# A change to a kernel

A Trainium2 kernel in raw Bass. Each change is traced through the code before it is run; then its result is given, and at the end why.

## The inputs

From the reference program:

~~~python
D_MODEL = 1024
BATCH = 1
SEQ = 1024
DEPTH = 1
DEC_BATCH = 8
DEC_SEQ = 1
PAST_LEN = 8192
PAGE_SIZE = 128
D_MIX = D_MODEL
C_A = D_MIX // 2
C_B = D_MIX - C_A
HEAD_A = 64
H_A = C_A // HEAD_A
LORA_DECAY = 32
LORA_AAA = 32
LORA_GATE = 96
N_SHIFT = 3 * C_A + LORA_DECAY + LORA_AAA + LORA_GATE
N_IN = N_SHIFT + 2 * C_B
SPLIT_A = (C_A, 2 * C_A, 3 * C_A, 3 * C_A + LORA_DECAY, 3 * C_A + LORA_DECAY + LORA_AAA)
CONV_W = 4
LRU_BLOCKS = 8
LRU_BW = C_B // LRU_BLOCKS
LRU_C = 8.0
N_GROUPS = 4
EXP_PER_GROUP = 4
N_EXPERTS = N_GROUPS * EXP_PER_GROUP
TOP_K = 2
D_EXPERT = 256
ALPHA = (2 * DEPTH) ** 0.25
BETA = (8 * DEPTH) ** -0.25
LN_EPS = 1e-5
GN_EPS = 64e-5
kernel_name = "hymba_rwkv7_rglru_hmoe_deepnorm_step"
~~~

The reference program's inputs, by name, type and shape:

~~~text
x_prompt: float32 [1, 1024, 1024]
x_sample: float32 [8, 1, 1024]
c_prompt: float32 [1, 1024]
c_sample: float32 [8, 1024]
state_wkv: float32 [1, 8, 8, 64, 64]
state_shift: float32 [1, 8, 1024]
state_conv: float32 [1, 8, 3, 512]
state_lru: float32 [1, 8, 512]
w_ada: float32 [1, 1024, 6144]
b_ada: float32 [1, 6144]
w_in: float32 [1, 1024, 2720]
mu_shift: float32 [1, 1696]
w0: float32 [1, 512]
w_decay_up: float32 [1, 32, 512]
a0: float32 [1, 512]
w_a_up: float32 [1, 32, 512]
w_g_up: float32 [1, 96, 512]
k_k: float32 [1, 512]
k_a: float32 [1, 512]
r_k: float32 [1, 8, 64]
lnx_gain: float32 [1, 512]
lnx_bias: float32 [1, 512]
conv_w: float32 [1, 4, 512]
conv_b: float32 [1, 512]
w_rgate: float32 [1, 8, 64, 64]
b_rgate: float32 [1, 512]
w_igate: float32 [1, 8, 64, 64]
b_igate: float32 [1, 512]
lru_lambda: float32 [1, 512]
w_out: float32 [1, 1024, 1024]
ln1_gain: float32 [1, 1024]
ln1_bias: float32 [1, 1024]
w_router_group: float32 [1, 1024, 4]
b_router_group: float32 [1, 4]
w_router_expert: float32 [1, 1024, 16]
b_router_expert: float32 [1, 16]
w_exp_gate: float32 [1, 16, 1024, 256]
w_exp_up: float32 [1, 16, 1024, 256]
w_exp_down: float32 [1, 16, 256, 1024]
ln2_gain: float32 [1, 1024]
ln2_bias: float32 [1, 1024]
~~~

## The kernel

This version passes the check below. Parts that the changes do not touch are left out, as marked.

~~~python
from contextlib import ExitStack
import numpy as np
import concourse.bass as bass
from concourse import mybir
ALU = mybir.AluOpType
ACT = mybir.ActivationFunctionType
F32 = mybir.dt.float32
I32 = mybir.dt.int32
U32 = mybir.dt.uint32
AX_X = mybir.AxisListType.X
P = 128
D_MODEL = 1024
KC = D_MODEL // P
SEQ = 1024
DEC = 8
NTOK = SEQ + DEC
NCOL = NTOK + DEC
NJ = 4
HEAD = 64
# ... lines 20 to 26 left out
DECAY = float(np.exp(-0.5))
# ... lines 28 to 44 left out
def build(nc, x_all, c_t, shift_t, wkv0, conv0, lru0, state_conv, w_ada, b_ada, w_in, w_lo, prm, mu_lo,
          w_wa_up, w_g_up, w_rg, w_ig, w_out, ln_rows, w_rt, b_rt, w_gu, w_dn,
          y_all, wkvp_o, wkvs_o, shift_o, conv_o, convs_o, lru_o):
# ... lines 48 to 50 left out
    mod_scr = nc.dram_tensor("mod_scr", (4, 9, D_MODEL), F32, kind="Internal").ap()
    h2_scr = nc.dram_tensor("h2_scr", (NTOK, D_MODEL), F32, kind="Internal").ap()
    slot_scr = nc.dram_tensor("slot_scr", (STEPS * P, D_MODEL), F32, kind="Internal").ap()
    with ExitStack() as ctx:
        def sb(name, shape, stack=ctx):
            return stack.enter_context(nc.sbuf_tensor(name, shape, F32))
        def sem(name):
            return ctx.enter_context(nc.semaphore(name))
        ps = ctx.enter_context(nc.psum_tensor("ps", [P, 8, 512], F32))
        arena = ctx.enter_context(nc.sbuf_tensor("arena", [P, ARENA], F32))
        at = [0]
        def take(n):
            at[0] += n
            assert at[0] <= ARENA
            return arena[:, at[0] - n:at[0]]
        def v3(ap, a):
            return ap.rearrange("p (a b) -> p a b", a=a)
        hT = v3(take(KC * NCOL), KC)
        yT_at = at[0]
        yT = v3(take(KC * NTOK), KC)
        modT = v3(take(16 * 9), 16)
        ident = take(P)
        blk_ones = take(P)
# ... lines 74 to 77 left out
        before = take(P)
# ... lines 79 to 82 left out
        diff_s = take(DEC)
        tok_id = take(9)
        valid = take(9)
        par = v3(take(NPRM * NJ), NPRM)
        der = v3(take(12 * NJ), 12)
# ... lines 88 to 95 stand in the diff
        sd = take(1)
        rs = take(1)
        knorm = take(16)
        gnorm = take(8)
        psm = take(3 * NJ * DEC).rearrange("p (q j b) -> p q j b", q=3, j=NJ)
# ... lines 101 to 113 left out
        consts_ready = sem("consts_ready")
# ... lines 115 to 131 left out
        outs = sem("outs")
        def names(*ns):
            return {n: sem(n) for n in ns}
        h = names("up_mm", "gate_mm", "k_turns", "bonus_mm", "y_turns",
                  "ta_ready", "sq_ready", "nrm_ready", "exp_ready", "gates_tanh",
                  "lru_exp", "lru_mult", "kinv_ready", "conv_ready", "cum_ready", "q_ready",
# ... lines 138 to 144 stand in the diff
        state_out = sem("state_out")
        s_zero = sem("s_zero")
        SAMP = {}
        for who, steps in (("pe", ("s_up", "s_norm", "s_gates", "s_bonmm", "s_turn", "s_yturn", "s_mean", "s_var")),
# ... lines 149 to 225 left out
        class Grp:
            def __init__(self, g):
# ... lines 228 to 230 left out
                def take(n):
                    nonlocal o
                    o += n
                    return grpb[:, o - n:o]
# ... lines 235 to 238 left out
                self.zt = self.z_flat.rearrange("p (w a t) -> p w a t", w=2, a=2)
                self.vb = take(512)
                self.vtok = self.vb[:, 0:256].rearrange("p (a t) -> p a t", a=2)
                self.btok = self.vb[:, 256:512].rearrange("p (a t) -> p a t", a=2)
# ... lines 243 to 249 stand in the diff
            def bank(self, i):
                return ps[:, self.b + i, :]
        grp = [Grp(0), Grp(1)]
        def pinv(hf, g):
# ... lines 254 to 258 left out
        yT_flat = arena[:, yT_at:yT_at + KC * NTOK]
        ada0 = ([yT_flat[:, NMOD * i:NMOD * (i + 1)] for i in range(4)] +
                [work[:, 5 * D_MODEL + NMOD * i:5 * D_MODEL + NMOD * (i + 1)] for i in range(2)] +
# ... lines 262 to 264 left out
        ada = [yT_flat[:, NTOK * (1 + 4 * i):NTOK * (1 + 4 * i) + NMOD] for i in range(2)]
        brow = v3(yT_flat[:, NTOK + NMOD:NTOK + NMOD + 1024], 2)
        mrow = v3(yT_flat[:, 5 * NTOK + NMOD:5 * NTOK + NMOD + 1024], 2)
        xn = ([work[:, D_MODEL * i:D_MODEL * (i + 1)] for i in range(5)] +
              [grpb[:, GB + D_MODEL * i:GB + D_MODEL * (i + 1)] for i in range(4)])
# ... lines 270 to 272 left out
        x1 = v3(take(9 * D_MODEL), 9)
        rowb = v3(take(4 * D_MODEL), 4)
# ... lines 275 to 290 left out
        lnr = v3(take(4 * D_MODEL), 4)
        rows_at = at[0]
        rows_s = v3(take(4 * D_MODEL), 4)
        late = at[0]
        xr2 = v3(take(2 * D_MODEL), 2)
        n2 = v3(take(2 * D_MODEL), 2)
        h2t = v3(take(KC * P), KC)
        wout = v3(arena[:, 0:KC * D_MODEL], KC)
# ... lines 299 to 307 left out
        s_row = take(5 * HEAD).rearrange("p (q k) -> p q k", q=5)
# ... lines 309 to 335 left out
        V, A, T, G = nc.vector, nc.scalar, nc.tensor, nc.gpsimd
        HV = {**h, **g_, **samp}
# ... lines 338 to 345 left out
        def _(sp):
# ... lines 347 to 352 left out
            sp.dma_start(hT[:, :, NTOK:NCOL], shift_t).then_inc(ld_prev, 16)
# ... lines 354 to 390 left out
            sp.wait_ge(outs, 16 * 5)
            for k in range(KC):
                sp.dma_start(wout[:, k, :], w_out[k]).then_inc(ld_wout, 16)
            sp.wait_ge(HV["half_done"], 2 * NJ)
            sp.wait_ge(HV["y_out"], 4 * NJ)
# ... lines 396 to 408 left out
            for i, (r0, rt) in enumerate(TILES):
# ... lines 410 to 412 left out
                if i == 6:
                    sp.wait_ge(outs, 16 * 8)
# ... lines 415 to 434 left out
            for i, (r0, rt) in enumerate(TILES):
                sp.wait_ge(y_ready, i + 1)
                sp.dma_start(y_all[r0:r0 + rt, :], fz[i][0:rt]).then_inc(y_stored, 16)
            sp.wait_ge(y_stored, 16 * 9)
        @block.gpsimd
        def _(pool):
            def link(ins):
                chain_p.on(ins)
                pool.wait_ge(chain_p.sem, chain_p.n)
# ... lines 444 to 461 left out
            G.memset(eps[:, 0:1], LN_EPS).then_inc(consts_ready, 1)
            link(G.memset(ident, 1.0))
            G.affine_select(out=ident, in_=ident, compare_op=ALU.is_equal, fill=0.0, base=0, pattern=[[-1, P]],
                            channel_multiplier=1).then_inc(consts_ready, 1)
# ... lines 466 to 487 left out
            G.tensor_scalar(blk_mean, blk_ones, 1.0 / HEAD, None, ALU.mult).then_inc(consts_ready, 1)
            pool.wait_ge(ht_dve, 10)
            pool.wait_ge(ht_act, 10)
            pool.dma_start(shift_o, hT[:, :, SEQ - 1:NTOK]).then_inc(outs, 16)
            pool.dma_start(convs_o, state_conv[:, 1:3, :]).then_inc(outs, 16)
# ... lines 493 to 503 left out
            for j in range(NJ):
# ... lines 505 to 507 left out
                pool.dma_start(conv_o[j], prec[:, PAD + SEQ - 3:PAD + NTOK]).then_inc(outs, 16)
# ... lines 509 to 519 left out
            pool.wait_ge(HV["y_out"], 16)
            pool.dma_start(s_Sf, wkv0).then_inc(HV["s_rows"], 16)
            pool.dma_start(wkvp_o.rearrange("j p v -> p j v"), sfin).then_inc(outs, 16)
# ... lines 523 to 542 left out
            pool.wait_ge(outs, 16 * 7)
            pool.wait_ge(*SAMP["s_y"])
            pool.dma_start(wkvs_o, s_Sf).then_inc(outs, 16)
# ... lines 546 to 551 left out
            pool.wait_ge(outs, 16 * 8)
            pool.dma_start(lru_o, lru_last).then_inc(outs, 16)
# ... lines 554 to 580 left out
            pool.wait_ge(outs, 16 * 9)
        @block.tensor
        def _(pe):
# ... lines 584 to 590 left out
            pe.wait_ge(consts_ready, 2)
# ... lines 592 to 607 left out
            pe.wait_ge(consts_ready, 3)
# ... lines 609 to 642 left out
            for j in range(NJ):
# ... lines 644 to 650 left out
                def norms(c):
# ... lines 652 to 661 left out
                    if c == 1:
                        pe.wait_ge(HV["ta_ready"], 2 * j + 2)
                        pe.wait_ge(HV["sq_ready"], 2 * j + 2)
                        for n in range(8):
                            mm = T.matmul(bank[3][:, 2 * n:2 * n + 2], prep_bufs[n // 4][0][:, P * (n % 4):P * (n % 4) + P],
                                          one_head(blk_ones), start=True, stop=True)
                        mm.then_inc(HV["k_turns"], 1)
                def spread(c):
                    if c == 2:
                        pe.wait_ge(HV["kinv_ready"], j + 1)
                        for n in range(8):
                            for hh in range(2):
                                mm = T.matmul(bank[4 + 2 * (n // 4)][HEAD * hh:HEAD * hh + HEAD, P * (n % 4):P * (n % 4) + P],
                                              knorm[:, 2 * n + hh:2 * n + hh + 1].to_broadcast([P, HEAD]), ident,
                                              start=True, stop=True)
                        mm.then_inc(HV["k_turns"], 1)
                def diagonals(c):
                    if c == 0:
                        pe.wait_ge(HV["bb_ready"], j + 1)
                        for hf in range(2):
                            for n in range(4):
                                t_ = slice(P * n, P * n + P)
                                for hh in range(2):
                                    r = slice(HEAD * hh, HEAD * hh + HEAD)
                                    mm = T.matmul(bank[3 + 2 * hf + hh][:, t_], kept[hf][2][r, t_], kept[hf][0][r, t_],
# ... lines 687 to 689 left out
                def bonuses(c):
                    if c == 0:
                        for hf in range(2):
                            pe.wait_ge(HV["gates_tanh"], 2 * j + hf + 1)
                            pe.wait_ge(HV["rkp_ready"], 2 * j + hf + 1)
                            T.matmul(bank[3 + 2 * hf], blk_ones, kept[hf][7], start=True,
# ... lines 696 to 711 left out
                for hf in range(2):
                    it = 2 * j + hf
                    t0 = PAD + hf * HALF
                    AR0, AR1, bb, k2, Bh, Kh, eP, rkp = kept[hf]
                    AR = ARs[hf]
                    def heads():
                        for hh in range(2):
                            for a in range(2):
                                yield hh, a, slice(HEAD * hh, HEAD * hh + HEAD)
                    def stage(g, name, waits, products):
                        gi = 2 * it + g
                        for w in waits:
                            pe.wait_ge(HV[w], gi + 1)
                        for out, lhs, rhs in products:
                            mm = T.matmul(out, lhs, rhs, start=True, stop=True)
                        mm.then_inc(HV[name], 1)
                    def zunit(g, b):
                        return grp[g].bank(b).rearrange("p (w a h t) -> p w a h t", w=2, a=2, h=2)
                    def toks(g, a):
                        return slice(grp[g].c0 + P * a, grp[g].c0 + P * a + P)
                    def grams(m, n, g, src):
                        q = grp[g]
                        for hh, a, r in heads():
                            mm = T.matmul(q.bank(2 * n + hh)[:, 256 * a:256 * a + 256], src[r, toks(g, a)],
# ... lines 736 to 741 left out
                    else:
                        pe.wait_ge(HV["y_roots"], 2 * it)
                        grams(1, 0, 1, bb)
                        pe.wait_ge(HV["half_done"], it)
                    grams(hf, 1, 1, k2)
                    def turn(m, g):
                        q = grp[g]
# ... lines 749 to 751 left out
                        for a in range(2):
                            for b_, o, src in ((2, 0, AR0_[:, toks(g, a)]), (2, 256, Kh_[:, toks(g, a)]),
                                               (3, 0, pv[:, v0 + P * a:v0 + P * a + P]),
                                               (3, 256, Bh_[:, toks(g, a)])):
                                mm = T.transpose(q.bank(b_)[:, o + P * a:o + P * a + P], src, ident)
# ... lines 757 to 761 left out
                    for g in range(2):
                        q = grp[g]
                        stage(g, "akv_mm", ("tok_out",),
                              [(q.bank(3)[:, P * a + HEAD * hh:P * a + HEAD * hh + HEAD], q.ak[:, hh, a, 0, :],
                                q.vtok[:, a, HEAD * hh:HEAD * hh + HEAD]) for hh, a, r in heads()])
                    pe.wait_ge(p_in, 80 * (j + 1))
                    for g in range(2):
                        q = grp[g]
                        stage(g, "u_mm", ("dt_out", "akv_out"),
                              [(zunit(g, 0)[:, :, a, hh], pinv(hf, g)[:, hh, a], q.z[:, :, a, hh]) for hh, a, r in heads()])
                    for g in range(2):
                        q = grp[g]
                        stage(g, "w_mm", ("u_out",),
                              [(zunit(g, 1)[:, :, a, hh], q.dtg[:, hh, a, 0, :], q.u[:, :, a, hh]) for hh, a, r in heads()])
                    for g in range(2):
                        q = grp[g]
                        stage(g, "z_mm", ("w_out",),
                              [(zunit(g, 2)[:, :, a, hh], pinv(hf, g)[:, hh, a], q.z[:, :, a, hh]) for hh, a, r in heads()])
                    for g in range(2):
                        q = grp[g]
# ... lines 782 to 789 stand in the diff
                            T.matmul(q.bank(1)[r, P * a:P * a + P], q.z[:, 1, a, hh, :], q.dtg[:, hh, a, 1, :],
                                     start=(a == 0), stop=False, skip_group_check=True)
                            T.matmul(q.bank(1)[r, P * a:P * a + P], q.vtok[:, a, r], q.ak[:, hh, a, 1, :],
                                     start=False, stop=False, skip_group_check=True)
                    def state_step(g, n):
                        q = grp[g]
                        gi = 2 * it + g
# ... lines 797 to 819 stand in the diff
                        state_step(0, n)
                    state_step(1, 0)
                    pe.wait_ge(HV["y_out"], 2 * it + 1)
                    if hf == 0:
                        grams(1, 0, 0, kept[1][2])
                    elif j < NJ - 1:
                        keys_chunk(j + 1, 0)
                    state_step(1, 1)
                    state_step(1, 2)
                    if hf == 0:
                        grams(1, 1, 0, kept[1][3])
                    state_step(1, 3)
                    T.matmul(bank[6], g_up[:, js], pgd[:, t0:t0 + HALF], start=True, stop=True)
                    pe.wait_ge(HV["y_out"], 2 * it + 2)
                    T.matmul(bank[4], blk_mean, Y, start=True, stop=True).then_inc(HV["y_turns"], 1)
                    if hf and j < NJ - 1:
                        keys_chunk(j + 1, 1)
                    pe.wait_ge(HV["y_roots"], 2 * it + 1)
                    for n in range(4):
                        mm = T.matmul(bank[5][:, 2 * n:2 * n + 2], tmp[:, P * n:P * n + P], one_head(blk_mean),
                                      start=True, stop=True)
                    mm.then_inc(HV["y_turns"], 1)
# ... lines 842 to 845 left out
                    pe.wait_ge(HV["y_sums"], 2 * it + 2)
                    for n in range(4):
                        for hh in range(2):
                            mm = T.matmul(bank[7][HEAD * hh:HEAD * hh + HEAD, P * n:P * n + P],
                                          gnorm[:, 2 * n + hh:2 * n + hh + 1].to_broadcast([P, HEAD]), ident,
# ... lines 851 to 853 left out
            for b_, lhs, rhs in ((4, wa_up[0:32], pwa[0:32]), (5, wa_up[32:64], pwa[32:64]), (6, g_up, pgd)):
                for j in range(NJ):
                    mm = T.matmul(bank[b_][:, DEC * j:DEC * j + DEC], lhs[:, P * j:P * j + P],
                                  rhs[:, PAD + SEQ:PAD + NTOK], start=True, stop=True)
            mm.then_inc(SAMP["s_up"][0], 1)
            pe.wait_ge(*SAMP["s_sq"])
            T.matmul(bank[3][:, 0:SN], blk_ones, s_t.rearrange("p j b -> p (j b)"), start=True,
# ... lines 861 to 874 left out
            def turn_h2(i):
# ... lines 876 to 882 left out
                for k in range(KC):
                    mm = T.transpose(ps[:, 4 + k // 4, P * (k % 4):P * (k % 4) + rt],
                                     n2[0:rt, i % 2, P * k:P * k + P], ident[0:rt, 0:rt])
# ... lines 886 to 896 left out
            T.matmul(bank[5][:, 0:SN], blk_ones, s_t1.rearrange("p j b -> p (j b)"), start=True,
# ... lines 898 to 904 left out
            for i in range(1, 9):
                if i == 4:
                    pe.wait_ge(HV["s_yrow"], 16)
                    T.transpose(bank[7][:, 0:SN], s_yrow, ident[0:SN, 0:SN]).then_inc(SAMP["s_yturn"][0], 1)
# ... lines 909 to 929 left out
            for i in range(9):
                mm = T.matmul(bank[1][:, NEXP * (i + 1):NEXP * 10].rearrange("p (i e) -> p i e", e=NEXP), ones,
                              asg[:, i:i + 1, :].to_broadcast([P, 9 - i, NEXP]), start=(i == 0), stop=(i == 8),
                              skip_group_check=True)
# ... lines 934 to 1001 left out
        def _(act):
            def link(ins):
                chain_a.on(ins)
                act.wait_ge(chain_a.sem, chain_a.n)
# ... lines 1006 to 1016 left out
            act.wait_ge(consts_ready, 1)
            A.activation(der[:, D_TMP, :], der[:, D_TMP, :], ACT.Ln, bias=ones[:, 0:1]).then_inc(par_tanh, 1)
            def turned_out(i):
                r0, rt = TILES[i]
                act.wait_ge(xn_turned, i + 1)
                A.activation(hT[:, 4:8, r0:r0 + rt],
                             ps[:, 1 + 2 * (i % 3), :].rearrange("p (k t) -> p k t", k=4)[:, :, 0:rt],
                             ACT.Copy).then_inc(ht_act, 1)
# ... lines 1025 to 1035 left out
            for k in HT_ACT:
                last = A.activation(hT[:, k, 0:SEQ], hT[:, k, 0:SEQ], ACT.Identity, bias=modT[:, k, 0:1],
                                    scale=modT[:, 8 + k, 0:1])
            last.then_inc(ht_act, 1)
            def chunk_out(n, c, dst, gate=None):
                c0, w = COLS[c]
                act.wait_ge(win_mm, 3 * n + c + 1)
                if gate is None:
                    A.activation(dst[:, PAD + c0:PAD + c0 + w], ps[0:dst.shape[0], c, 0:w], ACT.Copy).then_inc(win_out, 1)
# ... lines 1045 to 1049 left out
            def project_out(n, dst, beside=None, gate=None):
                for c in range(3):
                    chunk_out(n, c, dst, gate)
                    u = 3 * n + c
                    if u in (KC - 1, 2 * KC - 1):
                        act.wait_ge(mod_mm, KC + u + 1)
                        A.activation(mrow[:, u // KC, :], ps[:, 7, :], ACT.Copy).then_inc(mod_out, 1)
# ... lines 1057 to 1061 left out
            A.activation(pwa[0:32, PAD:PAD + NTOK], pwa[0:32, PAD:PAD + NTOK], ACT.Tanh).then_inc(lora_tanh, 1)
            A.activation(pgd[:, PAD:PAD + NTOK], pgd[:, PAD:PAD + NTOK], ACT.Tanh, scale=0.5).then_inc(lora_tanh, 1)
            act.wait_ge(params_ready, 1)
            for j in range(NJ):
# ... lines 1066 to 1090 left out
                def diagonals_out(c):
                    if c == 0:
                        for n in range(4):
                            act.wait_ge(HV["gram_d"], 4 * j + n + 1)
                            A.activation(diag[:, 512 * n:512 * n + 512], ps[:, 3 + n, :], ACT.Copy).then_inc(HV["d_out"], 1)
                if j:
                    act.wait_ge(outs, 16 * (2 + j))
# ... lines 1098 to 1113 left out
                for hf in range(2):
                    it = 2 * j + hf
                    eP = kept[hf][6]
                    def out(g, name, wait, dst, src):
                        act.wait_ge(HV[wait], 2 * it + g + 1)
                        A.activation(dst, src, ACT.Copy).then_inc(HV[name], 1)
                    for g in range(2):
                        q = grp[g]
                        act.wait_ge(HV["turned"], 2 * it + g + 1)
                        A.activation(q.vb, q.bank(3), ACT.Copy)
                        A.activation(q.kflat, q.bank(2)[:, 256:512], ACT.Copy)
                        A.activation(q.z_flat[:, 0:256], q.bank(2)[:, 0:256], ACT.Copy).then_inc(HV["tok_out"], 1)
                    for g in range(2):
                        q = grp[g]
                        out(g, "akv_out", "akv_mm", q.z_flat[:, 256:512], q.bank(3)[:, 0:256])
                    for g in range(2):
                        out(g, "u_out", "u_mm", grp[g].u_flat, grp[g].bank(0))
# ... lines 1131 to 1138 stand in the diff
                    act.wait_ge(HV["y_sums"], 2 * it + 1)
                    A.activation(tmp, Y, ACT.Square).then_inc(HV["y_roots"], 1)
                    if hf and j < NJ - 1:
                        chunk_out(7 + 5 * j, 1, pk)
                    act.wait_ge(HV["y_turns"], 3 * it + 2)
# ... lines 1144 to 1146 left out
            def tile_act(dst, src, f, scale, bias):
                for j in range(NJ):
                    s_ = dcol(scale, j) if isinstance(scale, int) else scale
                    last = A.activation(dst[:, j, :], src(j), f, scale=s_, bias=dcol(bias, j))
                return last
# ... lines 1152 to 1156 left out
            A.activation(s_g, ps[:, 6, 0:SN].rearrange("p (j b) -> p j b", j=NJ), ACT.Copy).then_inc(SAMP["s_wa"][0], 1)
# ... lines 1158 to 1169 left out
            def h2t_copy(i):
# ... lines 1171 to 1174 left out
                for n in range(2):
                    last = A.activation(h2t[:, 4 * n:4 * n + 4, 0:rt],
                                        ps[:, 4 + n, :].rearrange("p (k t) -> p k t", k=4)[:, :, 0:rt], ACT.Copy)
                last.then_inc(h2t_out, 1)
# ... lines 1179 to 1198 left out
            def rows_copy(s, b):
                act.wait_ge(xg_turned, s + 1)
                A.activation(xgt[b].rearrange("p k t -> p (k t)"), ps[:, 0:2, :].rearrange("p b x -> p (b x)"),
                             ACT.Copy).then_inc(xgt_out, 1)
# ... lines 1203 to 1205 left out
            def hidden_copy(s, b):
                act.wait_ge(hid_turned, s + 1)
                A.activation(hidt[b].rearrange("p c t -> p (c t)"), ps[:, 4 + b, 0:DEXP], ACT.Copy).then_inc(hidt_out, 1)
# ... lines 1209 to 1233 left out
            for i, (r0, rt) in enumerate(TILES):
                for a in range(2):
                    last = A.activation(wdiag[i][:, P * a:P * a + P], ident, ACT.Identity, scale=rt_s[5 + a][:, i:i + 1])
                last.then_inc(y_first, 1)
# ... lines 1238 to 1244 left out
        def _(dve):
            def link(ins):
                chain_v.on(ins)
                dve.wait_ge(chain_v.sem, chain_v.n)
# ... lines 1249 to 1256 left out
            TT, TS, STT = V.tensor_tensor, V.tensor_scalar, V.scalar_tensor_tensor
            V.memset(csg, 0.0).then_inc(silu_ready, 1)
            dve.wait_ge(par_tanh, 1)
            link(STT(out=csg[:, :, 0:9], in0=csg[:, :, 0:9], scalar=1.0, in1=cs, op0=ALU.add, op1=ALU.mult))
            done(TS(csg[:, :, 0:9], csg[:, :, 0:9], 0.5, None, ALU.mult), silu_ready, 2)
            dve.wait_ge(ld_const, 16 * 9)
            dve.wait_ge(consts_ready, 1)
            link(TS(brow0[64:128], brow0[64:128], 1.0, None, ALU.add))
# ... lines 1265 to 1270 stand in the diff
            link(TS(der[:, D_ML, :], der[:, D_ML, :], 4.0, None, ALU.mult))
            done(TS(der[:, D_NML, :], der[:, D_ML, :], -1.0, None, ALU.mult), params_ready, 1)
            def moments(src, rt, s_, n):
                V.bn_stats(st[0:rt, 0, :], src[:, 0:512])
# ... lines 1275 to 1300 left out
            hs_ = hT[:, :, SEQ:NTOK]
            link(TT(hs_, hs_, modT[:, 8:16, 1:9], ALU.mult))
            TT(hs_, hs_, modT[:, 0:8, 1:9], ALU.add).then_inc(ht_dve, 1)
            def shift(b_, o, n, mu, rows=P):
                link(TT(tmp[0:rows, 0:n], b_[:, o - 1:o - 1 + n], b_[:, o:o + n], ALU.subtract))
                return STT(out=b_[:, o:o + n], in0=tmp[0:rows, 0:n], scalar=mu, in1=b_[:, o:o + n],
                           op0=ALU.mult, op1=ALU.add)
            S0, S1 = PAD + SEQ, PAD + NTOK
            dve.wait_ge(win_out, 6)
            for b_, mu, rows in ((pwa, mu_wa, 64), (pgd, mu_gd, 96)):
# ... lines 1311 to 1313 left out
                link(STT(out=b_[:, S0:S1], in0=tmp[0:rows, 0:DEC], scalar=mu, in1=b_[:, S0:S1], op0=ALU.mult,
# ... lines 1315 to 1318 left out
            for j in range(NJ):
                def shift_tile(q, b_, mu):
# ... lines 1321 to 1324 left out
                    for o, n, before_, d_ in parts:
                        dst = psm[:, q, j, :] if n == DEC else b_[:, o:o + n]
                        last = STT(out=dst, in0=d_, scalar=pcol(mu, j), in1=b_[:, o:o + n], op0=ALU.mult, op1=ALU.add)
                        if n == DEC:
                            return last
                        lag(last)
# ... lines 1331 to 1336 left out
                V.memset(S[:, 0, :], 0.0).then_inc(s_zero, 1)
# ... lines 1338 to 1399 left out
                for k in range(1, 31):
# ... lines 1401 to 1404 left out
                    last = TT(m[:, 0:k, k + 1:32], m[:, 0:k, k + 1:32], prod, ALU.add)
                    if k < 30:
                        link(last)
                last.then_inc(HV["solved"], 1)
# ... lines 1409 to 1417 left out
                for xc, tr, ti, t2, hs in lru_bufs:
                    STT(out=t2, in0=hs, scalar=1.0, in1=t2, op0=ALU.add, op1=ALU.mult).then_inc(HV["q_ready"], 1)
# ... lines 1420 to 1432 left out
                for n, (xc, tr, ti, t2, hs) in enumerate(lru_bufs):
                    y_ = yT[:, NJ + j, HALF * n:HALF * n + HALF]
                    last = TT(y_, hs, y_, ALU.mult)
                done(last, HV["prep_done"], j + 1)
                for hf in range(2):
                    it = 2 * j + hf
                    n1 = it + 1
                    AR0, AR1, bb, k2, Bh, Kh, eP, rkp = kept[hf]
                    def banks2(g, b_, w):
                        return ps[:, 4 * g + b_:4 * g + b_ + 2, 0:w]
                    def strict_b(gi):
                        q = grp[gi % 2]
                        dve.wait_ge(HV["gram_b"], gi + 1)
                        TT(q.dtg.rearrange("p h a w t -> p (h a) (w t)"),
                           banks2(gi % 2, 0, 512).rearrange("p b (a x) -> p (b a) x", a=2),
                           mask_dt.rearrange("p w t -> p (w t)").unsqueeze(1).to_broadcast([P, 4, 256]),
                           ALU.mult).then_inc(HV["dt_out"], 1)
                    def strict_k(gi):
                        q = grp[gi % 2]
                        dve.wait_ge(HV["gram_k"], gi + 1)
                        TT(q.ak.rearrange("p h a w t -> p (h a) (w t)"),
                           banks2(gi % 2, 2, 512).rearrange("p b (a x) -> p (b a) x", a=2),
                           mask_ak.rearrange("p w t -> p (w t)").unsqueeze(1).to_broadcast([P, 4, 256]),
                           ALU.mult).then_inc(HV["ak_out"], 1)
                    if hf == 0:
                        strict_b(2 * it)
                        strict_b(2 * it + 1)
                        strict_k(2 * it)
                    else:
                        strict_b(2 * it + 1)
                    strict_k(2 * it + 1)
                    for g in range(2):
                        dve.wait_ge(HV["w_mm"], 2 * it + g + 1)
                        TT(grp[g].z_flat, grp[g].z_flat, grp[g].bank(1), ALU.add).then_inc(HV["w_out"], 1)
                    def transitions(g):
                        q = grp[g]
# ... lines 1469 to 1485 stand in the diff
                    for n in range(1, 4):
                        next_state(0, n)
                    next_state(1, 0)
                    if hf == 0:
                        strict_b(2 * it + 2)
                    next_state(1, 1)
                    next_state(1, 2)
                    if hf == 0:
                        strict_k(2 * it + 2)
                    next_state(1, 3)
                    dve.wait_ge(HV["y_turns"], 3 * it + 1)
                    TT(Y, Y, ps[:, 4, :], ALU.subtract).then_inc(HV["y_sums"], 1)
                    if hf:
                        dve.wait_ge(state_out, 8 * (it + 1))
                        lag(V.tensor_copy(sfin[:, j, :], S[:, 0, :]))
                    dve.wait_ge(HV["y_roots"], 2 * it + 2)
                    V.reciprocal(gnorm, gnorm).then_inc(HV["y_sums"], 1)
                    parts = [slice(GRP * g, GRP * g + GRP) for g in range(2)]
                    dve.wait_ge(HV["y_turns"], 3 * it + 3)
# ... lines 1505 to 1512 left out
            def pb(q):
                return par[:, q, :].unsqueeze(2).to_broadcast([P, NJ, DEC])
# ... lines 1515 to 1531 left out
            link(TT(s_t, s_t, der[:, D_OKA, :].unsqueeze(2).to_broadcast([P, NJ, DEC]), ALU.add))
# ... lines 1533 to 1586 left out
            dve.wait_ge(outs, 16 * 7)
# ... lines 1588 to 1735 left out
            for i, (r0, rt) in enumerate(TILES):
# ... lines 1737 to 1742 left out
                for c_ in parts:
                    lag(STT(out=z_[:, c_], in0=x1[0:rt, i, c_], scalar=ALPHA, in1=z_[:, c_], op0=ALU.mult, op1=ALU.add))
# ... lines 1745 to 1750 left out
                chain_v.on(STT(out=z_, in0=z_, scalar=mv[0:rt, 0:1], in1=lnr[0:rt, 2, :], op0=ALU.subtract, op1=ALU.mult))
            scales(8)
def kernel(x_prompt, x_sample, c_prompt, c_sample, state_wkv, state_shift, state_conv, state_lru,
           w_ada, b_ada, w_in, mu_shift, w0, w_decay_up, a0, w_a_up, w_g_up, k_k, k_a, r_k,
           lnx_gain, lnx_bias, conv_w, conv_b, w_rgate, b_rgate, w_igate, b_igate, lru_lambda,
           w_out, ln1_gain, ln1_bias, w_router_group, b_router_group, w_router_expert,
# ... lines 1757 to 1759 left out
    def tiles(v):
        return np.asarray(v).reshape(-1, P).T
    def rows(w):
        w = np.asarray(w)
        return w.reshape(KC, P, -1).transpose(1, 0, 2)
    x = np.concatenate([np.asarray(x_prompt)[0], np.asarray(x_sample)[:, 0]], 0)
    c = np.concatenate([np.asarray(c_prompt), np.asarray(c_sample)], 0)
    wi = np.asarray(w_in)[0]
# ... lines 1768 to 1770 left out
    mu = np.asarray(mu_shift)[0]
    st = np.asarray(state_wkv)[0].reshape(DEC, NJ, 2, HEAD, HEAD)
    d = {
        "x_all": x,
        "c_t": c.reshape(9, KC, P).transpose(2, 1, 0),
        "shift_t": np.asarray(state_shift)[0].reshape(DEC, KC, P).transpose(2, 1, 0),
        "wkv0": st.transpose(1, 0, 2, 3, 4).reshape(P, 2048),
        "conv0": np.asarray(state_conv)[0].reshape(DEC, 3, NJ, P).transpose(3, 2, 1, 0),
        "lru0": np.asarray(state_lru)[0].reshape(DEC, NJ, P).transpose(2, 1, 0),
        "state_conv": np.asarray(state_conv)[0],
        "w_ada": np.asarray(w_ada)[0],
        "b_ada": np.asarray(b_ada)[0].reshape(3, 4, 512).transpose(1, 0, 2).reshape(4, 1536),
        "w_in": np.stack([rows(wi[:, at[q] + P * j:at[q] + P * j + P]).reshape(P, KC * P)
                          for j in range(NJ) for q in ("k", "r", "rec", "v", "gate")]),
        "w_lo": rows(wi[:, 3 * ca:sh]).reshape(P, KC * 160),
        "prm": np.stack([tiles(v) for v in (
            mu[0:ca], mu[ca:2 * ca], mu[2 * ca:3 * ca], w0[0], a0[0], k_k[0], k_a[0], np.asarray(r_k)[0].reshape(-1),
            lnx_gain[0], lnx_bias[0], conv_w[0][0], conv_w[0][1], conv_w[0][2], conv_w[0][3], conv_b[0],
            b_rgate[0], b_igate[0], lru_lambda[0])], 1),
        "mu_lo": mu[3 * ca:].reshape(160, 1),
        "w_wa_up": np.concatenate([np.asarray(w_decay_up)[0], np.asarray(w_a_up)[0]], 0),
        "w_g_up": np.asarray(w_g_up)[0],
        "w_rg": np.asarray(w_rgate)[0].reshape(NJ, P, HEAD),
        "w_ig": np.asarray(w_igate)[0].reshape(NJ, P, HEAD),
        "w_out": np.asarray(w_out)[0].reshape(KC, P, D_MODEL),
        "ln_rows": np.stack([np.asarray(v)[0] for v in (ln1_gain, ln1_bias, ln2_gain, ln2_bias)]),
        "w_rt": rows(np.concatenate([np.asarray(w_router_group)[0], np.asarray(w_router_expert)[0]], 1)),
        "b_rt": np.concatenate([np.asarray(b_router_group)[0], np.asarray(b_router_expert)[0]]).reshape(1, 20),
        "w_gu": np.stack([np.asarray(w_exp_gate)[0], np.asarray(w_exp_up)[0]], 1)
# ... lines 1800 to 1806 stand in the diff
    for name, a in d.items():
        a = np.ascontiguousarray(a)
        arrays[f"in_{name}"] = a
        args[name] = nc.dram_tensor(f"in_{name}", a.shape, mybir.dt.from_np(a.dtype), kind="ExternalInput").ap()
    for name, shape in outs.items():
        args[name] = nc.dram_tensor(f"out_{name}", shape, F32, kind="ExternalOutput").ap()
    build(nc, **args)
# ... lines 1814 to 1821 stand in the diff
    conv_s = np.concatenate([o["convs_o"], cv[3:, None, :]], 1)
    lr = o["lru_o"].transpose(2, 1, 0).reshape(9, 512)
    cc = np.ascontiguousarray
    return (cc(y[None, :SEQ]), cc(y[SEQ:, None]), cc(wkv_p), cc(shf[None, 0:1]), cc(cv[None, None, 0:3]),
            cc(lr[None, 0:1]), cc(wkv_s), cc(shf[None, 1:]), cc(conv_s[None]), cc(lr[None, 1:]))
~~~

## The check

Each version is built for the chip and then run in the instruction-level simulator with its race detector on. The run must end, and the outputs must be finite and agree with the reference within bounds. A version can fail by a data race, a semaphore race, a deadlock, NaN or inf, wrong values, a read of memory that it has not written, or a refusal by the build. The simulator fills memory that was never written with NaN and refuses most reads of bytes that still belong to an earlier tile. The race detector takes semaphore waits and drains, with what follows from them, as order. Queue order serves between TensorE's matmuls and transposes, except in the row-tile case below; on another engine it does not order a compute instruction's write after an earlier compute instruction's read, whatever the distance. It also counts as data races, when nothing orders them, two engines on one PSUM bank and 32-partition quadrant, reads included; two matmuls from different row tiles of one tiling mode into one bank and quadrant; and two Pool instructions in which different Q7 cores both read or both write the same 16 partitions, the cores being counted from each operand's start partition. A wait on an engine's compute instruction covers its earlier compute instructions. Most reads of SBUF or PSUM bytes last written under another tensor's name are refused, padding included.

## Change 1, to the kernel above

~~~diff
--- before.py
+++ after.py
@@ -88,8 +88,10 @@
         mu_wa = take(1)[0:64]
         mu_gd = take(1)[0:96]
         eps = take(2)
-        S = v3(take(2 * P), 2)
-        sfin = v3(take(NJ * P), NJ)
+        S = v3(take(2 * HEAD), 2)
+        sfin = v3(take(NJ * HEAD), NJ)
+        ident_h = take(HEAD)
+        into = v3(take(2 * 4 * HEAD), 2)
         lru_last = v3(take(NJ * 9), NJ)
         st = v3(take(12), 2)
         mv = take(2)
@@ -138,7 +140,7 @@
                   "rkp_ready", "prep_done", "shifted", "bonus_out", "y_sums", "y_roots", "half_done")
         g_ = names("gram_b", "gram_k", "gram_d", "turned", "akv_mm", "u_mm", "w_mm", "z_mm", "rt_mm",
                    "bb_ready", "dt_out", "ak_out", "d_out", "tok_out", "akv_out", "solved",
-                   "u_out", "w_out", "z_out", "rh_out", "tt_out", "y_out")
+                   "u_out", "w_out", "z_out", "rh_out", "tt_out", "y_out", "into_mm", "into_out", "y_mm")
         lane_in = sem("lane_in")
         p_in = sem("p_in")
         state_mm = sem("state_mm")
@@ -243,7 +245,7 @@
                 self.kflat = take(256)
                 self.ktok = self.kflat.rearrange("p (a t) -> p a t", a=2)
                 o = (7168, 3328)[g]
-                self.tt = take(512).rearrange("p (c a t) -> p c a t", c=2, a=2)
+                self.tt = v3(take(4 * HEAD), 4)
                 self.rh = take(256)
                 self.u_flat = take(512)
                 self.u = self.u_flat.rearrange("p (w a h t) -> p w a h t", w=2, a=2, h=2)
@@ -782,8 +784,8 @@
                         stage(g, "rt_mm", ("z_out",),
                               [(q.bank(0)[r, P * a:P * a + P], q.z[:, 0, a, hh, :], q.dtg[:, hh, a, 1, :])
                                for hh, a, r in heads()] +
-                              [(q.bank(2 + c)[:, P * a:P * a + P], q.zt[HEAD * c:HEAD * c + HEAD, 0, a, :],
-                                q.btok[HEAD * c:HEAD * c + HEAD, a, :]) for a in range(2) for c in range(2)])
+                              [(q.bank(2 + c)[r, HEAD * a:HEAD * a + HEAD], q.zt[HEAD * c:HEAD * c + HEAD, 0, a, r],
+                                q.btok[HEAD * c:HEAD * c + HEAD, a, r]) for c in range(2) for hh, a, r in heads()])
                     def y_products(g):
                         q = grp[g]
                         for hh, a, r in heads():
@@ -797,23 +799,34 @@
                         if n == 0:
                             pe.wait_ge(HV["tt_out"], gi + 1)
                             pe.wait_ge(HV["rh_out"], gi + 1)
-                        a, c = n // 2, n % 2
-                        r = slice(HEAD * c, HEAD * c + HEAD)
-                        out = q.bank(2 + c)[:, 256:384]
                         cur = 4 * gi + n
-                        if cur >= 2:
-                            pe.wait_ge(state_out, cur - 1)
-                        T.matmul(out, q.btok[r, a, :], q.zt[r, 1, a, :], start=True, stop=False)
-                        T.matmul(out, q.ktok[r, a, :], q.vtok[r, a, :], start=False, stop=False)
                         if cur % 16 == 0:
                             pe.wait_ge(s_zero, j + 1)
                         if cur:
                             pe.wait_ge(state_out, cur)
-                        t_ = slice(P * a + HEAD * c, P * a + HEAD * c + HEAD)
-                        T.matmul(q.bank(1)[:, t_], S[:, n % 2, :], q.rh[:, t_], start=False,
-                                 stop=(n == 3), skip_group_check=True)
-                        T.matmul(out, q.tt[:, c, a, :], S[:, n % 2, :], start=False, stop=True).then_inc(state_mm, 1)
+                        out = q.bank(0)[:, 256 + HEAD * (n % 2):256 + HEAD * (n % 2) + HEAD]
+                        for hh in range(2):
+                            r = slice(HEAD * hh, HEAD * hh + HEAD)
+                            mm = T.matmul(out[r], q.tt[r, n, :], S[r, n % 2, :], start=True, stop=True)
+                        mm.then_inc(state_mm, 1)
+                        for hh in range(2):
+                            r = slice(HEAD * hh, HEAD * hh + HEAD)
+                            mm = T.matmul(q.bank(1)[r, HEAD * n:HEAD * n + HEAD], S[r, n % 2, :], q.rh[r, HEAD * n:HEAD * n + HEAD],
+                                     start=False, stop=(n == 3), skip_group_check=True)
+                        if n == 3:
+                            mm.then_inc(HV["y_mm"], 1)
+                    def into_state(g):
+                        q = grp[g]
+                        for c in range(2):
+                            t_ = slice(HEAD * c, HEAD * c + HEAD)
+                            for hh, a, r in heads():
+                                out = q.bank(2 + c)[r, 256 + HEAD * a:256 + HEAD * a + HEAD]
+                                T.matmul(out, q.btok[t_, a, r], q.zt[t_, 1, a, r], start=True, stop=False)
+                                mm = T.matmul(out, q.ktok[t_, a, r], q.vtok[t_, a, r], start=False, stop=True)
+                        mm.then_inc(HV["into_mm"], 1)
+                    into_state(0)
                     y_products(0)
+                    into_state(1)
                     state_step(0, 0)
                     y_products(1)
                     for n in range(1, 4):
@@ -1131,8 +1144,15 @@
                     for g in range(2):
                         out(g, "z_out", "z_mm", grp[g].z_flat, grp[g].bank(2))
                     for g in range(2):
+                        act.wait_ge(HV["into_mm"], 2 * it + g + 1)
+                        if 2 * it + g >= 2:
+                            act.wait_ge(state_out, 4 * (2 * it + g - 1))
+                        A.activation(into[:, g, :].rearrange("p (a c v) -> p c a v", a=2, c=2),
+                                     ps[:, 4 * g + 2:4 * g + 4, 256:384].rearrange("p c (a v) -> p c a v", a=2),
+                                     ACT.Copy).then_inc(HV["into_out"], 1)
+                    for g in range(2):
                         q = grp[g]
-                        act.wait_ge(state_mm, 4 * (2 * it + g + 1))
+                        act.wait_ge(HV["y_mm"], 2 * it + g + 1)
                         A.activation(Y[:, q.c0:q.c0 + GRP], q.bank(1)[:, 0:GRP], ACT.Copy).then_inc(HV["y_out"], 1)
                         if g == 0 and hf and j < NJ - 1:
                             chunk_out(7 + 5 * j, 0, pk)
@@ -1265,6 +1285,8 @@
             for d_, q_, m_ in ((D_W0, W0, 0.5), (D_A0, A0, 0.5), (D_RG, B_RG, 0.5), (D_IG, B_IG, 0.5)):
                 link(TS(der[:, d_, :], par[:, q_, :], m_, None, ALU.mult))
             link(TS(der[:, D_OKA, :], par[:, K_A, :], -1.0, 1.0, ALU.mult, ALU.add))
+            dve.wait_ge(consts_ready, 2)
+            link(TT(ident_h, ident[:, 0:HEAD], ident[:, HEAD:P], ALU.add))
             dve.wait_ge(par_tanh, 2)
             link(TS(der[:, D_ML, :], par[:, LAM, :], -1.0, 0.0, ALU.mult, ALU.max))
             link(TT(der[:, D_ML, :], der[:, D_ML, :], der[:, D_TMP, :], ALU.add))
@@ -1469,17 +1491,17 @@
                         gi = 2 * it + g + 1
                         dve.wait_ge(HV["rt_mm"], gi)
                         TT(q.rh, AR1[:, q.c0:q.c0 + GRP], q.bank(0)[:, 0:GRP], ALU.add).then_inc(HV["rh_out"], 1)
-                        link(TT(q.tt, banks2(g, 2, 256).rearrange("p c (a t) -> p c a t", a=2),
-                                blk_ones.unsqueeze(1).unsqueeze(1).to_broadcast([P, 2, 2, P]), ALU.mult))
                         for n in range(4):
-                            t_ = q.tt[:, n % 2, n // 2, :]
                             end = q.c0 + CHUNK * n + CHUNK - 1
-                            last = STT(out=t_, in0=ident, scalar=eP[:, end:end + 1], in1=t_, op0=ALU.mult, op1=ALU.add)
+                            last = STT(out=q.tt[:, n, :], in0=ident_h, scalar=eP[:, end:end + 1],
+                                       in1=q.bank(2 + n % 2)[:, HEAD * (n // 2):HEAD * (n // 2) + HEAD], op0=ALU.mult, op1=ALU.add)
                         last.then_inc(HV["tt_out"], 1)
                     def next_state(g, n):
+                        if n == 0:
+                            dve.wait_ge(HV["into_out"], 2 * it + g + 1)
                         dve.wait_ge(state_mm, 4 * (2 * it + g) + n + 1)
-                        TT(S[:, (n + 1) % 2, :], grp[g].bank(2 + n % 2)[:, 256:384], blk_ones,
-                           ALU.mult).then_inc(state_out, 1)
+                        TT(S[:, (n + 1) % 2, :], grp[g].bank(0)[:, 256 + HEAD * (n % 2):256 + HEAD * (n % 2) + HEAD],
+                           into[:, g, HEAD * n:HEAD * n + HEAD], ALU.add).then_inc(state_out, 1)
                     transitions(0)
                     next_state(0, 0)
                     transitions(1)
@@ -1800,7 +1822,7 @@
                   .reshape(NEXP, 2, KC, P, DEXP).transpose(0, 3, 2, 1, 4).reshape(NEXP, P, 4096),
         "w_dn": np.asarray(w_exp_down)[0].reshape(NEXP, 2, P, D_MODEL).transpose(0, 2, 1, 3).reshape(NEXP, P, 2048),
     }
-    outs = {"y_all": (NTOK, D_MODEL), "wkvp_o": (NJ, P, P), "wkvs_o": (P, 2048), "shift_o": (P, KC, 9),
+    outs = {"y_all": (NTOK, D_MODEL), "wkvp_o": (NJ, P, HEAD), "wkvs_o": (P, 2048), "shift_o": (P, KC, 9),
             "conv_o": (NJ, P, 11), "convs_o": (DEC, 2, 512), "lru_o": (P, NJ, 9)}
     nc = _bacc.Bacc("TRN2", target_bir_lowering=False, num_devices=1)
     arrays, args = {}, {}
@@ -1814,8 +1836,7 @@
     r = _run(nc, [arrays], core_ids=[0]).results[0]
     o = {name: r[f"out_{name}"] for name in outs}
     y = o["y_all"]
-    sb_ = o["wkvp_o"].reshape(NJ, 2, HEAD, 2, HEAD)
-    wkv_p = np.stack([sb_[:, q, :, q, :] for q in range(2)], 1).transpose(0, 1, 3, 2).reshape(1, 1, 8, HEAD, HEAD)
+    wkv_p = o["wkvp_o"].reshape(NJ, 2, HEAD, HEAD).transpose(0, 1, 3, 2).reshape(1, 1, 8, HEAD, HEAD)
     wkv_s = o["wkvs_o"].reshape(NJ, DEC, 2, HEAD, HEAD).transpose(1, 0, 2, 3, 4).reshape(1, DEC, 8, HEAD, HEAD)
     shf = o["shift_o"].transpose(2, 1, 0).reshape(9, D_MODEL)
     cv = o["conv_o"].transpose(2, 0, 1).reshape(11, 512)
~~~

### Trace

1. Hunks in order.
- Arena: `S` becomes [P,2,64], `sfin` [P,4,64]; `ident_h` (64) and `into` (2x256) are new.
- Semaphores `into_mm`, `into_out` and `y_mm` are added.
- `self.tt` goes from 512 to 256 columns, so `rh` and `u_flat` slide down.
- `rt_mm`: transitions go per head to columns 0:128 of group banks 2 and 3.
- `state_step`: the product moves to bank 0, columns 256:384; `into_state` writes banks 2 and 3, columns 256:384; call order changes.
- ACT: `into` copies are added, and the Y copy waits on `y_mm`.
- DVE: `ident_h` is built, `transitions` loses one instruction, and `next_state` adds `into` to bank 0.
- Host: `wkvp_o` is (4,128,64), unpacked per head.

2. Space. `S` gives back 128 columns and `sfin` 256; `ident_h` and `into` take 64 + 512. Net growth is 192 fp32 columns, or 768 bytes. `ARENA` is in left-out lines, so the total cannot be formed. The group buffer only shrinks.

3. Is `ident_h` ready and right? `dve.wait_ge(consts_ready, 2)` comes before `link(TT(ident_h, ident[:, 0:HEAD], ident[:, HEAD:P], ALU.add))`. The Pool increments are eps first, then `affine_select` on ident, and the tensor queue uses the same count of 2 for ident. Row p gets its 1 at column p mod 64, the per-head diagonal needed. It closes on that wait.

4. Are the maths of the head split sound? `tt[r, n, :]` takes `bank(2 + n%2)[:, 64*(n//2):...]`. For n=0: bank 2, columns 0:64; n=1: bank 3, columns 0:64; n=3: bank 3, columns 64:128. `rt_mm` writes c=n%2, a=n//2 at `HEAD * a`, so they agree. The off-head blocks formerly masked by `blk_ones` are no longer computed. `into` is laid out by `"p (a c v) -> p c a v"`, so chunk n=2a+c is at 64n, which `next_state` reads. The values agree.

5. Operand rules. The STT has `ident_h` in SBUF and one PSUM input; `next_state` has one PSUM and one SBUF input. Outputs are fp32. The matmuls in `state_step` take rows `r` and write partitions `r`, so row tile 64hh writes only quadrants of its own head. In `into_state` row tile 64c writes only bank 2+c, so two row tiles never share a bank there. Both close.

6. Accumulation. In `into_state`, `start=True` for (hh,a) is followed directly by its `start=False` partner before the next start. Clearing bits in the bank leaves finished data alone. In bank 1, `start=(a == 0)` comes before any state product. Bank 0's new start=True products follow finished `rt_mm` sums. This closes.

7. Deadlock? Trip it=0: ACT waits `into_mm`>=1, then 2; both come from `into_state(0)` and `into_state(1)`, issued before `state_step(0, 0)`'s waits are relevant to group 1? In the printed order it is `into_state(0)`, `y_products(0)`, `into_state(1)`, `state_step(0, 0)`. So both increments precede. For it=1, g=1, ACT waits `state_out` >= 4*(3-1)=8, all from it=0. For it=7, g=1, it waits 56, again from earlier trips. DVE waits `into_out` 1 before `state_out` 1, and ACT needs nothing of it. No cycle.

8. Who orders `into_state(0)` against DVE's reads of group banks 2 and 3? In the old code the first writes to columns 256:384 of those banks stood below
`pe.wait_ge(HV["tt_out"], gi + 1)`.
Those writes are now in `into_state`, which contains no wait. Trace it=0, g=0. PE issues `rt_mm` for group 0 (count 1), then waits `z_out`>=2 and issues `rt_mm` for group 1 (count 2), then at once `T.matmul(out, q.btok[t_, a, r], q.zt[t_, 1, a, r], ...)` into ps bank 2, partitions 0:64, columns 256:320. DVE, after `rt_mm`>=1, does the `rh` addition from bank 0, then four STTs with `in1=q.bank(2 + n % 2)[...]`: banks 2, 3, 2, 3 on all 128 partitions. `tt_out` becomes 1 only after the last.

9. Could another wait between `rt_mm` and `into_state(0)` imply `tt_out`>=1? The only one is group 1's `z_out`>=2, which ACT gives after `z_mm`. ACT does not wait on `tt_out` or `rh_out` in that chain. `y_products` is fully printed and has no wait either. PE's `tt_out` wait first comes in `state_step(0, 0)`, after both `into_state` calls. So nothing orders PE's write with DVE's read on the same bank and quadrant. The PSUM page of the Trainium skill keys the hazard by bank and quadrant, so disjoint columns do not help. The suspicion holds on every trip for group 0 (banks 2 and 3).

10. ACT's new copy reads `ps[:, 4 * g + 2:4 * g + 4, 256:384]` after `into_mm`, also unordered with the same STT reads. Reads by two engines on one bank count too, so this is a second conflict of one origin.

11. Bank 0's new tenant. For g=1 it is ps bank 4. `T.matmul(bank[4], blk_mean, Y, ...)` waits `y_out` >= 2*it+2, which now follows `y_mm`. The DVE `next_state(1, 3)` waits only `state_mm`, and reads `grp[1].bank(0)[:, 320:384]`, which is ps bank 4. PE has no wait on that last `state_out` before the mean matmul, in the printed lines. Formerly it read bank 7. This is another unordered pair.

12. S reuse. The y product with S now trails the `state_mm` increment. At n=3 it reads S[1]; `next_state(g, 3)` writes S[0], and the next writer of S[1] waits for a later `state_mm`, which covers earlier PE work. It closes there.

13. Weighing. Values, counts and operand rules come out sound. The small arena growth is unseen against its limit. The unguarded `into_state(0)` writes to banks being read by `transitions(0)` lack any order from the first trip, and are expected to be reported first as a data race, with the bank 4 pair behind it.

Verdict before the run: it fails with a data race (chance of passing: 4 in 100).

### Result

The version failed with a data race.

~~~text
PsumBankConflict: PSUM bank conflict (core 0): PE WRITE(ps) and the earlier DVE READ(ps) both use PSUM bank 2, partitions 0-31, and nothing orders them: the earlier instruction is DVE instruction #239 and engine PE is only synchronized with DVE instructions through #235.
Prior Instruction I-5703 : DVE TensorScalarPtr out=[dt.float32@arena_set+47817:[[53000, 128], [1, 64]]] in=[dt.float32@arena_set+18603:[[53000, 128], [1, 64]], dt.float32@arena_set+35592:[[53000, 128], [1, 1]], dt.float32@ps_set+1088:[[4096, 128], [1, 64]]] op0=AluOpType.mult reverse0=False op1=AluOpType.add reverse1=False apply_transpose=False is_tensor_scalar_addr=False is_scalar_tensor_tensor=True is_tensor_tensor_scan=False negate_second_output=False 
Current Instruction I-1394 :  PE Matmult out=[dt.float32@ps_set+1280:[[4096, 64], [1, 64]]] in=[dt.float32@arena_set+42825:[[53000, 64], [1, 64]], dt.float32@arena_set+43337:[[53000, 64], [1, 64]]] start_tensor_calc=True stop_tensor_calc=False tile_size=(64, 64) tile_position=(0, 0) 
~~~

## Trying a fix

Steps 8 and 9 found it. `ps_set+1280` is bank 2, column 256, the first `into_state(0)` write; DVE #239 at `ps_set+1088` is the n=2 STT, while PE is synchronized only through #235. The patch also guards step 11's bank 4 pair.

~~~diff
--- before.py
+++ after.py
@@ -818,4 +818,5 @@
                     def into_state(g):
                         q = grp[g]
+                        pe.wait_ge(HV["tt_out"], 2 * it + g + 1)
                         for c in range(2):
                             t_ = slice(HEAD * c, HEAD * c + HEAD)
@@ -827,6 +828,6 @@
                     into_state(0)
                     y_products(0)
+                    state_step(0, 0)
                     into_state(1)
-                    state_step(0, 0)
                     y_products(1)
                     for n in range(1, 4):
@@ -845,4 +846,5 @@
                     T.matmul(bank[6], g_up[:, js], pgd[:, t0:t0 + HALF], start=True, stop=True)
                     pe.wait_ge(HV["y_out"], 2 * it + 2)
+                    pe.wait_ge(state_out, 8 * (it + 1))
                     T.matmul(bank[4], blk_mean, Y, start=True, stop=True).then_inc(HV["y_turns"], 1)
                     if hf and j < NJ - 1:
~~~

Waiting for `tt_out` orders every STT read before `into_state` writes and before ACT copies them. `into_state(1)` must follow `state_step(0, 0)`: DVE reaches `transitions(1)` only after `next_state(0, 0)`, which needs that step's `state_mm`. The `state_out` count 8 * (it + 1) covers the last bank 4 read, and its producer needs nothing later from PE. The remaining risk is a conflict in left-out code or a row-tile pair in banks 0 or 1. Chance of passing: 82 in 100.

The patched version passed the check.

The run confirms that the two waits and the new order build, end and pass the check; the patched version was not run on a chip. The patch cures the fault and keeps the whole change. It gives up the start of each `into_state` before its group's `tt_out`, and the place of `into_state(1)` before `state_step(0, 0)`. The bank 4 wait was not run alone, so its need rests on step 11.

## Why change 1 failed

The deciding rule is in the check and in the PSUM page of the Trainium skill: two engines conflict by bank and quadrant, so disjoint columns do not help. Before the change, the wait on `tt_out` in `state_step` stood above the first of these products.

The same page says that a TensorE write colliding with a VectorE read raises an error and mostly corrupts the read, so a chip is harmed whenever the two overlap.

The trace in hindsight. The forecast of a data race was right. Steps 8 and 9 decided it, and they hold for group 0.

Two further faults were named. Step 10's ACT read is closed in the patched version by the same `tt_out` wait, since `into_mm` now comes after it. Step 11's bank 4 pair is closed by `pe.wait_ge(state_out, 8 * (it + 1))`. Neither was reported in the failing run, which stopped earlier.

Step 2 left the arena total open because `ARENA` is not printed; the build went through, so it fits. Step 7's finding of no cycle rested on the old call order and was not run to the end in the failing version. With both waits on `tt_out`, that order would have locked PE and DVE, so `into_state(1)` had to move. The pass supports steps 4, 5 and 12 on simulator values and order.

To carry over. When PSUM products are moved above an existing wait, list every other engine that may still read or write any column of that bank and quadrant, and find the wait that orders each one with the moved write. When an accumulator moves to another bank, repeat this for the reads and writes by other engines that come before and after it in its new bank, and for the reads of the accumulator itself.
